# A change to a kernel

A Trainium2 kernel in raw Bass. Each change is traced through the code before it is run; then its result is given, and at the end why.

## The inputs

From the reference program:

~~~python
D_MODEL = 1024
BATCH = 1
SEQ = 256
DEPTH = 1
CHUNK = 64
N_META = 16
Q_BLOCK = 128
EPS = 1e-6
GLA_HEADS = 4
GLA_DK = 64
GLA_DV = 128
GLA_GATE_RANK = 16
GLA_TAU = 16.0
GLA_QK = GLA_HEADS * GLA_DK
GLA_VW = GLA_HEADS * GLA_DV
MLA_HEADS = 4
MLA_Q_RANK = 256
MLA_KV_RANK = 128
MLA_NOPE = 128
MLA_ROPE = 64
MLA_V = 128
MLA_OUT = MLA_HEADS * MLA_V
ROPE_BASE = 10000.0
D_MIX = GLA_VW + MLA_OUT
IN_WIDTHS = (GLA_QK, GLA_QK, GLA_VW, GLA_VW, GLA_GATE_RANK, MLA_Q_RANK, MLA_KV_RANK, MLA_ROPE)
D_IN = sum(IN_WIDTHS)
N_GROUPS = 8
EXPERTS_PER_GROUP = 8
N_EXPERTS = N_GROUPS * EXPERTS_PER_GROUP
TOP_K = 2
D_EXPERT = 512
MOE_BLOCK = 128
DEPTH_2 = 2
N_MEM = 256
N_MIXERS = 2
D_MIX_2 = D_MODEL
XA_HEADS = 4
XA_HEAD_DIM = D_MODEL // 16
D_XA = XA_HEADS * XA_HEAD_DIM
D_TOK = D_MIX_2 - D_XA
CONV_WIDTH = 3
ML_HEADS = 4
ML_HEAD_DIM = D_TOK // ML_HEADS
ML_CHUNK = 64
QK_CONV_WIDTH = 4
D_FF = 256 * int(math.ceil(8 * D_MODEL / 3 / 256))
LN_EPS = 1e-5
def setup_inputs(seed=0):
    out = dict(first_inputs(seed))
    for name, value in second_inputs(seed + 1).items():
        if name != "x":
            out[name + "_2"] = value
    return out
def setup_inputs(seed=0):
    import zlib
    import numpy as np
    out = dict(_drawn_inputs(seed))
    spreads = {}
    factors = {'gla_out_norm': 17.936,
     'mla_q_norm': 5.203,
     'mla_kv_norm': 6.314,
     'router_group_b': 33.719,
     'router_expert_b': 21.985,
     'head_norm_g_2': 29.938,
     'gla_b_a': 3.688,
     'ffn_norm': 7.242}
    for name, (base, spread) in spreads.items():
        noise = np.random.default_rng([zlib.crc32(name.encode()), seed]).standard_normal(out[name].shape)
        drawn = base * np.exp(spread * noise) if base else spread * noise
        out[name] = __import__('jax').numpy.asarray(drawn.astype(out[name].dtype))
    for name, factor in factors.items():
        out[name] = (out[name] * factor).astype(out[name].dtype)
    return out
~~~

## The kernel

This version passes the check below. Parts that the changes do not touch are left out, as marked.

~~~python
import numpy as np
from contextlib import ExitStack
import concourse.bass as bass
from concourse import mybir
F32 = mybir.dt.float32
I32 = mybir.dt.int32
ALU = mybir.AluOpType
ACT = mybir.ActivationFunctionType
AX = mybir.AxisListType
P = 128
D = 1024
KD = D // P
S = 256
TT = S // P
META = 16
L = S + META
# ... lines 17 to 21 left out
GH, DK, DV = 4, 64, 128
RANK, TAU = 16, 16.0
# ... lines 24 to 28 left out
NG, EG, NE, DE = 8, 8, 64, 512
# ... lines 30 to 37 left out
SLOTS = 8
XCHUNKS = 3 * NE
XH, XD = 4, 64
NM = 256
# ... lines 42 to 85 left out
V_ROUTE = counts("h0", "h1", "u0", "u1", "ut0", "ut1", "gexp", "dexp", "hot", "cmp", "table")
class Front:
    def __init__(self, K, M, E, Y):
        self.K, self.M, self.E, self.Y, self.nc, self.ps, self.dram = K, M, E, Y, K.nc, K.ps, K.dram
        sem = K.sem
        self.ld = {n: sem("f_ld_" + n) for n in ("x0", "x1", "small", "params", "a", "lat", "k", "q", "v", "r", "out", "mem", "kv")}
        self.made, self.shown, self.masked = sem("f_made"), sem("f_shown"), sem("f_masked")
        self.turned, self.proj, self.gla, self.mla, self.mem, self.route = (
            sem("f_" + n) for n in ("turned", "proj", "gla", "mla", "mem", "route"))
        self.a_norm, self.a_proj, self.a_gla, self.a_mla, self.a_mem, self.a_route = (
            sem("f_a_" + n) for n in ("norm", "proj", "gla", "mla", "mem", "route"))
        self.v_u, self.v_ut, self.v_gla, self.v_mla, self.v_route = (sem("f_v_" + n) for n in ("u", "ut", "gla", "mla", "route"))
    def sync(self, sp):
        K, M, Y, ld, dram = self.K, self.M, self.Y, self.ld, self.dram
        w_in = dram["w_in"][0].rearrange("(k p) n -> p k n", p=P)
        wqb = dram["mla_w_qb"][0].rearrange("(k p) (h n) -> k p h n", p=P, h=MH)
        def params(dst, src):
            sp.dma_start(dst, src).then_inc(ld["params"], 16)
        for t in range(TT):
            sp.dma_start(K.h[:, t, :], dram["x"][0, t * P:(t + 1) * P, :]).then_inc(ld[f"x{t}"], 16)
        sp.dma_start(M.Wa[:, :, 0:ROPE], w_in[:, :, C_KR:C_KR + ROPE]).then_inc(ld["a"], 16)
        sp.dma_start(M.Wa[:, :, ROPE:ROPE + RANK], w_in[:, :, C_A:C_A + RANK]).then_inc(ld["a"], 16)
        sp.dma_start(M.Wlat[:, :, :], w_in[:, :, C_QL:C_QL + QR + KVR]).then_inc(ld["lat"], 16)
        sp.dma_start(M.Wk[:, :, :], w_in[:, :, C_K:C_K + GH * DK]).then_inc(ld["k"], 16)
        sp.dma_start(M.Wq[:, :, :], w_in[:, :, C_Q:C_Q + GH * DK]).then_inc(ld["q"], 16)
        sp.dma_start(M.Wv[:, :, :], w_in[:, :, C_V:C_V + GH * DV]).then_inc(ld["v"], 16)
# ... lines 112 to 118 left out
        for half in range(2):
            lo = half * ROPE
            for dst, src in ((slice(META, L), slice(0, S)), (slice(0, META), slice(S, L))):
                params(M.cos[lo:lo + ROPE, dst], dram["rope_cos"][:, src])
                params(M.sin[lo:lo + HR, dst], dram["rope_sin"][HR:ROPE, src])
                params(M.sin[lo + HR:lo + ROPE, dst], dram["rope_sin"][0:HR, src])
        sp.dma_start(M.Wr[:, :, :], w_in[:, :, C_R:C_R + GH * DV]).then_inc(ld["r"], 16)
# ... lines 126 to 129 left out
        params(M.fng[:, :], dram["ffn_norm"][0].rearrange("(p k) -> p k", k=KD))
        sp.wait_ge(self.turned, 4)
        sp.dma_start(Y.mem[:, :, :], dram["mem_2"][0].rearrange("(t p) d -> p t d", p=P)).then_inc(ld["mem"], 16)
        sp.dma_start(K.wout[:, :, :], dram["w_out"][0].rearrange("(k p) n -> p k n", p=P)).then_inc(ld["out"], 16)
# ... lines 134 to 150 stand in the diff
        uS = M.uT
        us = M.uT[:, :, META:L]
        def group(o, lhs, rhs):
            for k in range(KD):
                i = pe.matmul(o, lhs(k), rhs(k), start=(k == 0), stop=(k == KD - 1))
            return i
# ... lines 157 to 167 left out
        pe.wait_ge(ld["a"], 32)
        pe.wait_ge(self.v_ut, 5)
        group(ps[0:ROPE + RANK, 5, 0:L], lambda k: M.Wa[:, k, :], lambda k: uS[:, k, :]).then_inc(self.proj, 1)
        pe.wait_ge(ld["lat"], 16)
        group(ps[:, 6, 0:L], lambda k: M.Wlat[:, k, QR:QR + KVR], lambda k: uS[:, k, :]).then_inc(self.proj, 1)
        for m in range(2):
            i = group(ps[:, 7, m * S:(m + 1) * S], lambda k: M.Wlat[:, k, m * P:(m + 1) * P], lambda k: us[:, k, :])
        i.then_inc(self.proj, 1)
        pe.wait_ge(ld["small"], 112)
# ... lines 177 to 180 left out
        pe.wait_ge(ld["k"], 16)
        for pair in range(2):
            group(ps[:, 2 + pair, 0:L], lambda k: M.Wk[:, k, pair * P:(pair + 1) * P], lambda k: uS[:, k, :]).then_inc(self.proj, 1)
# ... lines 184 to 190 left out
        pe.wait_ge(ld["q"], 16)
# ... lines 192 to 195 left out
        pe.wait_ge(ld["v"], 16)
        group(ps[:, 1, :], lambda k: us[:, k, 0:P], lambda k: M.Wv[:, k, :]).then_inc(self.proj, 1)
        pe.wait_ge(ld["params"], 16 * N_PARAMS)
# ... lines 199 to 204 left out
        group(ps[:, 2, :], lambda k: us[:, k, P:S], lambda k: M.Wv[:, k, :]).then_inc(self.proj, 1)
# ... lines 206 to 244 left out
        pe.wait_ge(ld["mem"], 16)
        for t in range(TT):
            pe.wait_ge(self.a_mla, A_MLA["qn"] if t == 0 else A_MLA["vv"])
            for k in range(KD):
                i = pe.transpose(ps[:, 4 + 2 * t + k // 4, (k % 4) * P:(k % 4 + 1) * P], Y.mem[:, t, k * P:(k + 1) * P], K.ident[:, :])
            i.then_inc(self.mem, 1)
        pe.wait_ge(ld["r"], 16)
        for n in range(2):
            pe.wait_ge(self.a_mem, 2)
            for hh in (2 * n, 2 * n + 1):
                i = group(ps[:, 4 + n, (hh % 2) * S:(hh % 2 + 1) * S], lambda k: M.Wr[:, k, hh * P:(hh + 1) * P], lambda k: us[:, k, :])
            i.then_inc(self.proj, 1)
        pe.wait_ge(self.a_gla, A_GLA["kem"])
        for n, (b, lo) in enumerate(((3, 0), (3, S), (0, 0), (0, S))):
            for hh in range(GH):
                pair, par = divmod(hh, 2)
                o = ps[64 * par:64 * (par + 1), b, lo + pair * P:lo + (pair + 1) * P]
                cols = slice(pair * P + 64 * par, pair * P + 64 * (par + 1))
# ... lines 263 to 276 left out
                if hh % 2:
                    i.then_inc(self.mla, 1)
        pe.wait_ge(self.a_mem, 4)
        scores(0, lambda hh: (6 + hh // 2, (hh % 2) * S), META + P)
# ... lines 281 to 296 stand in the diff
            for hh in range(GH):
                pair, par = divmod(hh, 2)
                o = lambda a, z: ps[:, 3 * (hh // 2), (hh % 2) * S + a:(hh % 2) * S + z]
                pe.matmul(o(t * P, (t + 1) * P), M.v[:, t, hh * DV:(hh + 1) * DV], M.att[:, t, hh, :], start=True, stop=False)
                for c in (2 * t, 2 * t + 1):
                    i = pe.matmul(o(c * CH, (c + 1) * CH), M.st[:, c, pair, :], M.qz[:, pair, par, c * CH:(c + 1) * CH],
# ... lines 303 to 327 left out
        pe.wait_ge(ld["out"], 16)
# ... lines 329 to 334 left out
        pe.wait_ge(self.a_mla, A_MLA["y"])
        for t in range(TT):
            for n in range(2):
                for k in range(4, KD):
# ... lines 339 to 369 stand in the diff
        pe.matmul(ps[0:1, 7, 0:OVER_QUADS * QUAD], K.ones[0:NE, 0:1], M.cmp[:, :], start=True, stop=True).then_inc(self.route, 1)
    def scalar(self, a):
        K, M, Y, ps, ld, dram = self.K, self.M, self.Y, self.ps, self.ld, self.dram
        def copy(dst, src, sem, **kw):
            a.activation(dst, src, ACT.Copy, **kw).then_inc(sem, 1)
        two = lambda b, n: ps[:, b:b + 2, 0:n]
        for dst, src in ((M.hM[:, :], dram["meta_tokens"]), (M.mixg[:, :], dram["mix_norm"][0].rearrange("(k p) -> p k", p=P)),
# ... lines 377 to 380 left out
            a.dma_start(dst, src, allow_slow_non_contiguous=True).then_inc(ld["small"], 16)
# ... lines 382 to 386 left out
        for t in range(TT):
            a.wait_ge(ld[f"x{t}"], 16)
            K.ac(a, a.activation(M.junk[:, :], K.h[:, t, :], ACT.Square, scale=D ** -0.5, accum_out=M.ss[:, t:t + 1]))
            inverse_root(M.rs[:, t:t + 1], M.ss[:, t:t + 1], P).then_inc(self.a_norm, 1)
        a.wait_ge(ld["small"], 112)
        K.ac(a, a.activation(M.junk[0:META, :], M.hM[:, :], ACT.Square, scale=D ** -0.5, accum_out=M.ssM[:, :]))
# ... lines 393 to 396 left out
        a.wait_ge(self.proj, PROJ["kv"])
# ... lines 398 to 434 left out
        for half in range(2):
            r = slice(64 * half, 64 * (half + 1))
            copy(M.ke_t[r, :, half, :], ps[r, 3, :].rearrange("p (t n) -> p t n", t=TT), self.a_gla)
# ... lines 438 to 441 left out
        for t in range(TT):
            a.wait_ge(self.mem, t + 1)
            for b in range(2):
                copy(Y.memT[:, 4 * b:4 * b + 4, t * P:(t + 1) * P], ps[:, 4 + 2 * t + b, :].rearrange("p (k n) -> p k n", k=4), self.a_mem)
# ... lines 446 to 449 left out
        for qt in range(TT):
            for hh in range(MH):
# ... lines 452 to 454 left out
                src = ps[:, 6 + hh // 2, (hh % 2) * S:(hh % 2) * S + META + P] if qt == 0 else ps[:, (1, 2, 4, 5)[hh], 0:L]
                a.activation(M.sc[:, n, 0:src.shape[1]], src, ACT.Exp, bias=M.mx[:, n:n + 1], scale=SCALE,
# ... lines 457 to 466 left out
        copy(M.pTb[:, :, :], ps[:, 2, :].rearrange("p (h t) -> p h t", h=MH), self.a_mla)
        copy(M.pTm[:, :, P:S], ps[0:META, 4, :].rearrange("p (h t) -> p h t", h=MH), self.a_mla)
        for n in range(2):
            a.wait_ge(self.gla, GLA["on0"] + n)
# ... lines 471 to 497 stand in the diff
        G8 = lambda ap, n: ap.unsqueeze(2).broadcast_to([P, TT, n])
        natural = lambda t, b: ps[:, 2 * t + b, :].rearrange("p (k n) -> p k n", k=4)
        v.memset(K.ones4[:, :], 1.0)
        v.memset(K.eps[:, 1:2], LN_EPS)
# ... lines 502 to 529 left out
        v.wait_ge(ld["params"], 16 * N_PARAMS)
# ... lines 531 to 550 left out
        for par in range(2):
# ... lines 552 to 595 left out
        for t in range(TT):
            v.wait_ge(self.route, ROUTE["h0"] + t)
            v.tensor_tensor(K.h[:, t, :], K.h[:, t, :], ps[:, 4 + 2 * t:6 + 2 * t, :].rearrange("p b n -> p (b n)"),
                            ALU.add).then_inc(self.v_route, 1)
        for t in range(TT):
            v.wait_ge(self.a_route, t + 1)
            v.tensor_scalar(K.u[:, t, :].rearrange("p (k n) -> p k n", k=KD), K.h[:, t, :].rearrange("p (n k) -> p k n", k=KD),
                            M.rs[:, t:t + 1], None, ALU.mult).then_inc(self.v_route, 1)
        for t in range(TT):
# ... lines 605 to 609 left out
            i.then_inc(self.v_route, 1)
# ... lines 611 to 615 left out
        v.tensor_tensor(M.ge8[:, :, :], gl, G8(M.t0[:, :], NG), ALU.subtract).then_inc(self.v_route, 1)
# ... lines 617 to 630 left out
        v.tensor_tensor(M.ee[:, :], M.m2[:, :], M.m1[:, :], ALU.subtract).then_inc(self.v_route, 1)
# ... lines 632 to 636 left out
        v.tensor_tensor(M.hot[:, :, :], M.x1[:, :, :], M.x2[:, :, :], ALU.add).then_inc(self.v_route, 1)
# ... lines 638 to 662 left out
    def bounds(self, v):
        K, M, ps = self.K, self.M, self.ps
# ... lines 665 to 668 left out
        v.tensor_scalar(M.cmp[:, :], K.iota[0:NE, 0:OVER_QUADS * QUAD], M.ecol[:, 0:1], None, ALU.is_ge).then_inc(self.v_route, 1)
    def table(self, v):
        K, M, ps = self.K, self.M, self.ps
        v.wait_ge(self.route, ROUTE["be"])
        v.tensor_scalar(K.table[:, 0:OVER_QUADS * QUAD], ps[0:1, 7, 0:OVER_QUADS * QUAD], float(NE - 1), None, ALU.min)
        v.tensor_copy(K.table[:, OVER_QUADS * QUAD:OVER_QUADS * QUAD + 1], M.ends[0:1, NE - 1:NE]).then_inc(self.v_route, 1)
    def gpsimd(self, g):
        K, M = self.K, self.M
# ... lines 677 to 693 left out
        K.pc(g, g.affine_select(out=K.earlier[:, :], in_=K.ones[:, :], compare_op=ALU.is_gt, fill=0.0, base=0, pattern=[[1, P]],
                                channel_multiplier=-1))
# ... lines 696 to 720 left out
class Experts:
    def __init__(self, K, E, N, X, front):
        sem = K.sem
        self.front = front
        self.K, self.E, self.N, self.X, self.nc, self.ps = K, E, N, X, K.nc, K.ps
        self.spent = sem("e_spent")
        (self.select, self.x_mm, self.x_out, self.mix_mm, self.mix_out, self.gate_out, self.hid, self.h_mm, self.h_out, self.y_out,
         self.c_mm, self.summed) = (sem("e_" + n) for n in ("select", "x_mm", "x_out", "mix_mm", "mix_out", "gate_out", "hid", "h_mm",
                                                            "h_out", "y_out", "c_mm", "summed"))
        self.ld_ln, self.ln_mm, self.ln_out, self.ld_rows = sem("e_ld_ln"), sem("e_ln_mm"), sem("e_ln_out"), sem("e_ld_rows")
        self.o_arrived = [sem("o_arrived0"), sem("o_arrived1")]
        (self.o_gate_mm, self.o_up_mm, self.o_done, self.o_select, self.o_x_mm, self.o_x_out, self.o_mix_out, self.o_gate, self.o_hid,
         self.o_h_mm, self.o_h_out, self.o_y, self.o_c_mm, self.o_chain, self.o_reuse, self.o_summed) = (
            sem("o_" + n) for n in ("gate_mm", "up_mm", "done", "select", "x_mm", "x_out", "mix_out", "gate", "hid", "h_mm", "h_out",
                                    "y", "c_mm", "chain", "reuse", "summed"))
    def over(self, eng):
        n = OVER_QUADS * QUAD
        eng.wait_ge(self.front.v_route, V_ROUTE["table"])
        return eng.value_load(self.K.table[0:1, n:n + 1], min_val=0, max_val=OVER_BLOCKS)
    def sync(self, sp):
        K, E = self.K, self.E
        src = [K.dram["expert_w_" + kind][0].rearrange("e (p k) n -> e p (k n)", p=P) for kind in ("gate", "up", "down")]
# ... lines 743 to 759 left out
    def tensor(self, pe):
        K, E, N, ps = self.K, self.E, self.N, self.ps
# ... lines 762 to 771 left out
        def into(b, slot0, x):
            for k in range(KD):
                for j in range(QUAD):
                    i = pe.matmul(ps[SLOT * j:SLOT * (j + 1), b, :], E.xT[:, x, k, SLOT * j:SLOT * (j + 1)],
                                  E.W[:, slot0 + j, k * DE:(k + 1) * DE], start=(k == 0), stop=(k == KD - 1))
            return i
        def out_of(slot0):
            for f in range(4):
                for c in range(2):
                    for j in range(QUAD):
                        i = pe.matmul(ps[SLOT * j:SLOT * (j + 1), 2 + c, :], E.hT[:, f, SLOT * j:SLOT * (j + 1)],
                                      E.W[:, slot0 + j, f * D + c * 512:f * D + (c + 1) * 512], start=(f == 0), stop=(f == 3))
            return i
        def turn_hid():
            for f in range(4):
                i = pe.transpose(ps[:, 0, f * P:(f + 1) * P], E.hid[:, f::4], K.ident[:, :])
            return i
        def combine(x, t):
            for c in range(2):
                i = pe.matmul(ps[:, 6 - 2 * t + c, :], E.mixT[:, x, t, :], E.y[:, c * 512:(c + 1) * 512], start=True, stop=True)
            return i
        def pick(q):
# ... lines 794 to 797 left out
            if q:
                pe.wait_ge(self.mix_out, q)
# ... lines 800 to 803 left out
        pick(0)
        self.front.blocks(pe)
        for q in range(QUADS):
            at = 3 * QUAD * q
            pe.wait_ge(self.x_out, 2 * q + 2)
            if q == 0:
                pe.wait_ge(self.mix_out, 1)
            wait_four(at)
# ... lines 812 to 817 stand in the diff
                pe.transpose(ps[:, 7, 0:104], N.lnr[:, :], K.ident[0:104, 0:104])
                pe.transpose(ps[:, 7, 104:170], N.cqr[:, :], K.ident[0:66, 0:66]).then_inc(self.ln_mm, 1)
            wait_four(at + QUAD)
            into(1, (at + QUAD) % SLOTS, q % 2).then_inc(self.spent, QUAD)
            pe.wait_ge(self.hid, q + 1)
            turn_hid().then_inc(self.h_mm, 1)
            pe.wait_ge(self.h_out, q + 1)
            wait_four(at + 2 * QUAD)
            out_of((at + 2 * QUAD) % SLOTS).then_inc(self.spent, QUAD)
            if q == 0:
# ... lines 828 to 833 stand in the diff
            combine(q % 2, 1).then_inc(self.c_mm, 1)
            if q == OVER_AT - 1:
                x = q % 2
                used = self.over(pe)
# ... lines 838 to 855 left out
    def scalar(self, a):
        K, E, N, ps, dram = self.K, self.E, self.N, self.ps, self.K.dram
        def mix_copy(x):
            return a.activation(E.mixT[:, x, :, :], ps[:, 6, 0:TT * P].rearrange("p (t n) -> p t n", t=TT), ACT.Copy)
# ... lines 860 to 878 stand in the diff
                a.activation(N.lnT[:, :], ps[:, 7, 0:170], ACT.Copy).then_inc(self.ln_out, 1)
            a.wait_ge(self.h_mm, q + 1)
            a.activation(E.hT[:, :, :], ps[:, 0, :].rearrange("p (f n) -> p f n", f=4), ACT.Copy).then_inc(self.h_out, 1)
            if q == QUADS - 1:
                a.activation(N.warm[:, :], K.eps[:, 3:4], ACT.Sqrt)
            a.wait_ge(self.spent, at + 3 * QUAD)
            a.activation(E.y[:, :], ps[:, 2:4, :].rearrange("p b n -> p (b n)"), ACT.Copy).then_inc(self.y_out, 1)
            if q == OVER_AT - 1:
                x = q % 2
                used = self.over(a)
                with a.Fori(0, OVER_QUADS) as o:
                    with a.If(used > o * QUAD):
# ... lines 891 to 895 left out
                        a.activation(E.hT[:, :, :], ps[:, 0, :].rearrange("p (f n) -> p f n", f=4), ACT.Copy).then_inc(self.o_h_out, 1)
                        a.wait_ge(self.o_done, o + 1)
                        a.wait_ge(self.o_mix_out, o + 1)
                        a.activation(E.y[:, :], ps[:, 2:4, :].rearrange("p b n -> p (b n)"), ACT.Copy).then_inc(self.o_y, 1)
    def vector(self, v):
        K, E, N, ps = self.K, self.E, self.N, self.ps
        def hots(slot):
            for t in range(TT):
                for n in range(2):
                    v.tensor_scalar(E.one[:, n, t, :], K.iota[:, :], slot(n, t), K.gate[:, n, t:t + 1], ALU.is_equal, ALU.mult)
                    i = v.tensor_scalar(E.one[:, 2 + n, t, :], K.iota[:, :], slot(n, t), None, ALU.is_equal)
            return i
        def blend():
            v.tensor_tensor(E.mix[:, :, :], E.one[:, 0, :, :], E.one[:, 1, :, :], ALU.add)
            return v.tensor_tensor(E.pick[:, :, :], E.one[:, 2, :, :], E.one[:, 3, :, :], ALU.add)
        def gathered(x, b):
            return v.tensor_tensor(E.xT[:, x, 4 * b:4 * b + 4, :], ps[:, 4 + b, :].rearrange("p (k n) -> p k n", k=4),
# ... lines 913 to 929 left out
        for q in range(QUADS):
# ... lines 931 to 935 left out
            v.tensor_tensor(E.hid[:, :], E.act[:, :], ps[:, 1, :], ALU.mult).then_inc(self.hid, 1)
# ... lines 937 to 941 left out
            if q == OVER_AT - 1:
                x = q % 2
                used = self.over(v)
                with v.Fori(0, OVER_QUADS) as o:
                    with v.If(used > o * QUAD):
# ... lines 947 to 956 left out
                        v.tensor_tensor(E.hid[:, :], E.act[:, :], ps[:, 1, :], ALU.mult).then_inc(self.o_hid, 1)
# ... lines 958 to 981 left out
def whole(K, M, E, N, X, Y, out):
    nc, ps, sem, dram, h = K.nc, K.ps, K.sem, K.dram, K.h
# ... lines 984 to 992 left out
    front = Front(K, M, E, Y)
# ... lines 994 to 1004 left out
    E, QE = CW - 1, QW - 1
# ... lines 1006 to 1017 left out
    with nc.Block() as block:
        @block.sync
        def _(sp):
            def load(i, dst, src):
# ... lines 1022 to 1025 left out
                sp.dma_start(dst, src).then_inc(arrived[i % RING], 16)
# ... lines 1027 to 1055 left out
        def _(pe):
# ... lines 1057 to 1144 left out
            def group(i, bank):
                wait_chunk(pe, i)
                for f2 in range(2):
                    for k in range(KD):
                        mm = pe.matmul(ps[:, bank, f2 * S:(f2 + 1) * S], w8(i)[:, k, f2 * P:(f2 + 1) * P], N.xT[:, k, :],
                                       start=(k == 0), stop=(k == KD - 1))
                mm.then_inc(s["spent"], 1)
# ... lines 1152 to 1223 left out
            def lstm():
# ... lines 1225 to 1270 left out
                PART = [(0, 1, 0), (2, 1, 64), (3, 4, 0), (5, 4, 64)]
# ... lines 1272 to 1274 left out
                for st in range(TT):
                    for hh in range(HH):
                        o = ps[:, 4 + hh // 2, (hh % 2) * S:(hh % 2 + 1) * S] if st == 0 else ps[:, 6, hh * P:(hh + 1) * P]
                        A, B, lo = PART[hh]
# ... lines 1279 to 1321 left out
        def _(a):
# ... lines 1323 to 1334 left out
            def spread(j, t):
                a.wait_ge(s["turned"], 4 * j + 2 * t + 2)
                for k in range(4):
                    src = ps[:, 2 * t + 1, k * P:(k + 1) * P]
# ... lines 1339 to 1346 left out
            def ffn(n, j, first=False):
# ... lines 1348 to 1352 left out
                def keep(c):
                    base = 4 if c % 2 == 0 else 0
                    a.wait_ge(s["lone"], NFC * n + c + 1)
                    a.activation(N.p1[:, c % 2, :, :], ps[:, base, 0:FC].rearrange("p (w t) -> p w t", w=2), ACT.Copy).then_inc(s["kept"], 1)
                keep(0)
                keep(1)
                for c in range(NFC):
                    a.wait_ge(s["post"], NFC * n + c + 1)
                    if c >= 2:
                        a.wait_ge(s["hid"], NFC * n + c - 1)
# ... lines 1363 to 1368 left out
                a.activation(N.pd[:, :], ps[:, DB[1], :], ACT.Copy).then_inc(s["kept"], 1)
# ... lines 1370 to 1376 left out
            def p_out(q):
                a.wait_ge(q["xt_mm"], 1)
                a.activation(X.xpT[:, :, :, :].rearrange("p n m t -> p (n m t)"), ps[:, 4:8, :].rearrange("p b n -> p (b n)"),
                             ACT.Copy).then_inc(q["xt_out"], 1)
            def conv():
                def gate(g):
                    a.wait_ge(s["spent"], AT_CONV + 2 * g + 2)
                    a.activation(X.cg[:, 2 * g:2 * g + 2, :], ps[:, (1 + 2 * g) % 4, :].rearrange("p (j t) -> p j t", j=2),
                                 ACT.Copy).then_inc(cs["gate"], 1)
# ... lines 1386 to 1393 left out
            def lstm():
# ... lines 1395 to 1406 left out
                for n, i in enumerate((1, 4, 7, 10)):
                    a.activation(X.qkh[:, n, :], X.cv[64:128, i, :], ACT.Copy).then_inc(ls["silu"], 1)
# ... lines 1409 to 1423 left out
            for t in range(TT):
                a.wait_ge(moe.summed, TT * (QUADS - 1) + t + 1)
                K.ac(a, a.activation(N.junk[:, :], h[:, t, :], ACT.Square, accum_out=N.ss[:, t:t + 1]))
                a.activation(N.root[:, t:t + 1], N.ss[:, t:t + 1], ACT.Sqrt, bias=K.eps[:, 0:1], scale=1.0 / D).then_inc(s["sumsq"], 1)
# ... lines 1428 to 1436 left out
        def _(v):
# ... lines 1438 to 1454 left out
            def spread(j, t):
                v.wait_ge(s["turned"], 4 * j + 2 * t + 1)
                for k in range(4):
                    src = ps[:, 2 * t, k * P:(k + 1) * P]
# ... lines 1459 to 1483 left out
            def merged(n, j, scale, last):
# ... lines 1485 to 1491 left out
                v.wait_ge(s["kept"], (NFC + 1) * (n + 1))
# ... lines 1493 to 1567 left out
            def ffn(n, j, again=False):
                at = AT_FFN[n]
                def post(cc):
# ... lines 1571 to 1573 left out
                    if cc >= 2:
                        v.wait_ge(s["act"], NFC * n + cc - 1)
                        v.wait_ge(s["hid"], NFC * n + cc - 1)
# ... lines 1577 to 1580 left out
                    v.wait_ge(s["kept"], (NFC + 1) * n + cc + 1)
                    one = N.p1[:, cc % 2, :, :]
# ... lines 1583 to 1592 left out
                def hidden(cc):
                    v.wait_ge(s["act"], NFC * n + cc + 1)
                    v.tensor_tensor(N.hT[:, cc, :, :], N.act[:, cc % 2, :, :], N.cb[:, cc % 2, :, 1, :], ALU.mult).then_inc(s["hid"], 1)
                def hidden_sums(cc):
                    v.wait_ge(s["hid"], NFC * n + cc + 1)
# ... lines 1598 to 1628 left out
            def queries(q, bank, at):
                v.wait_ge(s["spent"], at + 1)
                src = ps[:, bank, :].rearrange("p (j t) -> p j t", j=2)
                v.tensor_copy(X.qx[:, 0::2, :], src[0:64, :, :]).then_inc(q["qx"], 1)
                v.tensor_copy(X.qx[:, 1::2, :], src[64:128, :, :]).then_inc(q["qx"], 1)
# ... lines 1634 to 1643 left out
            def turned_out(q):
                v.wait_ge(q["xy_mm"], 1)
                v.tensor_copy(X.mixT[:, 6:8, :], ps[:, 5, :].rearrange("p (m t) -> p m t", m=2)).then_inc(q["xy_out"], 1)
# ... lines 1647 to 1676 left out
            def lstm():
# ... lines 1678 to 1702 left out
                def values(n):
                    v.wait_ge(s["spent"], at + 8 + n)
                    for t in range(TT):
                        lo = n * FC
                        while lo < (n + 1) * FC:
                            hh, off = divmod(lo, HD)
                            m = min(HD - off, (n + 1) * FC - lo)
                            i = v.tensor_copy(X.va[:, t, hh, off:off + m], ps[:, n, t * FC + lo - n * FC:t * FC + lo - n * FC + m])
                            lo += m
                    i.then_inc(ls["va"], 1)
# ... lines 1713 to 1800 left out
def place(nc, into, prefix, at, end, **shapes):
    for name, (shape, dt) in shapes.items():
        into.tiles[name] = nc.alloc_sbuf_tensor_at(prefix + name, list(shape), dt, offset=at)
        at += -(-int(np.prod(shape[1:])) * 4 // 32) * 32
        assert at <= end, (name, at - end)
    return at
def f(*shape):
    return (shape, F32)
def network(nc, dram, out):
    K = Kit()
    K.nc, K.dram = nc, dram
    with ExitStack() as ctx:
        K.sem = lambda name: ctx.enter_context(nc.semaphore(name))
        K.vc, K.ac, K.pc = Chain(K.sem("v_chain")), Chain(K.sem("a_chain")), Chain(K.sem("p_chain"))
        K.ps = ctx.enter_context(nc.psum_tensor("banks", [P, 8, 512], F32))
# ... lines 1816 to 1818 left out
        end = base + size
        c0 = place(nc, K, "c_", base, end, ident=f(P, P), ones=f(P, P), earlier=f(P, P), iota=f(P, P), iota_i=((P, P), I32), eps=f(P, 4),
                   iotaq=f(P, QUADS), h=f(P, TT, D), ones4=f(HH, S))
        c1 = place(nc, K, "c_", c0, end, memk=f(64, 2, XH, NM))
        at = place(nc, K, "c_", c1, end, memv=f(P, 2, TT, XH * XD))
        N, E, M, X, Y = Kit(), Kit(), Kit(), Kit(), Kit()
        at = place(nc, N, "n_", at, end, lnT=f(P, 170), stats=f(P, TT, 2, 6), mv=f(P, TT, 2), root=f(P, TT), ss=f(P, TT), warm=f(P, 1))
        at = place(nc, K, "k_", at, end, gate=f(P, 2, TT), slot=f(P, 2, TT), slotq=f(P, QUADS, 2 * TT),
                   table=((1, OVER_QUADS * QUAD + 1), I32))
        work = place(nc, E, "e_", at, end, fng=f(P, KD))
        A = end - SLOTS * 16384
        T = [A + n * 16384 for n in range(SLOTS)]
        place(nc, E, "e_", A, end, W=f(P, SLOTS, 4 * D))
        place(nc, X, "x_", A, T[4], ring=f(P, RING, KD * FC))
        low = place(nc, K, "k_", work, A, u=f(P, TT, D))
        E.arrived = [K.sem(f"e_arrived{n}") for n in range(SLOTS)]
        M.fng = E.fng
        place(nc, M, "p_", T[0], T[1], Wk=f(P, KD, GH * DK), Wq=f(P, KD, GH * DK))
        place(nc, M, "p_", T[1], T[2], Wa=f(P, KD, ROPE + RANK), Wlat=f(P, KD, QR + KVR))
        place(nc, M, "p_", T[2], T[3], Wv=f(P, KD, GH * DV))
        place(nc, M, "p_", T[3], T[4], Wr=f(P, KD, GH * DV))
        place(nc, K, "k_", T[4], T[6], wout=f(P, KD, D))
        place(nc, M, "p_", T[6], end, hM=f(META, D), uM=f(META, D), uT=f(P, KD, L), qT=f(P, 2, S), kT=f(P, 2, L), gx=f(P, 2, L), ge=f(P, 2, L),
              gl=f(P, 2, L), gb=f(P, 2, L), keep=f(P, 2, L))
        place(nc, M, "q_", T[0], T[1], kn=f(P, MH, L), qn=f(P, MH, S), qr=f(P, 2, S), vv=f(P, TT, MH * MV))
# ... lines 1844 to 1850 stand in the diff
        place(nc, M, "p_", c1, c1 + 4096, sqkv=f(P, L), krS=f(ROPE, L), rt=f(ROPE, L))
        w0 = place(nc, M, "w_", low, A, v=f(P, TT, GH * DV), qz=f(P, 2, 2, S))
        w1 = place(nc, M, "w_", w0, A, wqn=f(P, 2, MH, NOPE))
        w2 = place(nc, M, "w_", w1, A, vM=f(P, GH * DV), kem=f(P, 2, 4, 2 * META))
        w3 = place(nc, M, "w_", w2, A, wqr=f(P, 2, MH, ROPE), wqs=f(P, 2, MH, ROPE), wkvb=f(P, 1024), cos=f(P, L), sin=f(P, L), qlT=f(P, 2, S),
                   kvT=f(P, L))
        w4 = place(nc, M, "w_", w3, A, wr=f(P, KD, NG + NE), br=f(P, NG + NE))
        k0 = max(w4, low + 31 * 1024)
        w4 = place(nc, M, "w_", k0, A, ke=f(P, 2, L), krz=f(P, 2, L))
        w5 = place(nc, M, "w_", w4, A, wa2=f(RANK, GH * DK), late=f(1, P), inv128=f(P, P), inv256=f(P, P),
# ... lines 1861 to 1866 stand in the diff
        place(nc, M, "q_", k0, w4, junk2=f(P, D))
        place(nc, M, "p_", w5, A, rtq=f(P, 2, S))
        place(nc, M, "r_", w2, w3, lg=f(P, TT, NG + NE), t0=f(P, TT), t1=f(P, TT), ge8=f(P, TT, NG), tmp8=f(P, TT, EG),
              gh=f(P, TT, NG), gp=f(P, TT), e64=f(P, TT, NE), sel=f(P, TT, EG), m1=f(P, TT), m2=f(P, TT), h1=f(P, TT, EG),
              h2=f(P, TT, EG), ee=f(P, TT), x1=f(P, TT, NE), x2=f(P, TT, NE), hot=f(P, TT, NE), cnt=f(P, NE),
# ... lines 1872 to 1880 stand in the diff
        place(nc, X, "x_", n1, A - 4096, mixT=f(P, KD, S), qx=f(XD, XH, S), xo=f(P, TT, XH * XD),
              og=f(P, TT, TOK), room=f(P, 3, 512), xmx=f(P, TT * XH), xsum=f(P, TT * XH), wgate=f(P, KD, 2 * HH), bg=f(HH, 2), hg=f(P, TOK), fx=f(HH, S), fe=f(HH, S),
              ar=f(HH, S), Mr=f(HH, S), em=f(HH, S), col=f(P, 16), den=f(P, TT * HH, 1), hst=f(P, 8, 6), hmv=f(P, 8, 2), hrs=f(P, 8))
        place(nc, X, "x_", n1, A - 4096, act=f(P, 2, 4, P), cb=f(P, 2, 4, 2, P), us=f(P, 3, 2, P), xs=f(P, 4, 4, P), p1=f(P, 2, 2, P))
        place(nc, X, "x_", n1 + 4096, A - 4096, ud=f(P, 3, 512), pd=f(P, 512))
        place(nc, X, "x_", T[4], end, sums=f(P, SUMS, 4, 512), hT=f(P, NFC, 4, P), hs=f(P, 4, 4, P))
        place(nc, X, "x_", T[4], end, xp=f(P, TT * XH, NM), xpT=f(P, TT * XH, 2, P), pad=f(P, 12, S + QW - 1), cv=f(P, 12, S),
              qkh=f(64, 4, S), rowsel=f(HH, HH, P), wt=f(P, TT, HH, S), va=f(P, TT, HH, HD + 1))
        N.xT, N.b, N.act, N.hT, N.cb, N.us, N.xs, N.ud, N.sums, N.hs, N.p1, N.pd = X.xT, X.b, X.act, X.hT, X.cb, X.us, X.xs, X.ud, X.sums, X.hs, X.p1, X.pd
        X.hh = X.pad[:, :, :].rearrange("p i t -> p (i t)")[:, 0:TT * TOK].rearrange("p (t n) -> p t n", t=TT)
        X.cg = X.wt[:, :, :, :].rearrange("p a b t -> p (a b) t")[:, 0:6, :]
        N.junk = X.xp[:, 0:4, :].rearrange("p n m -> p (n m)")
        whole(K, M, E, N, X, Y, out)
_INS = ['x', 'meta_tokens', 'mix_norm', 'w_in', 'gla_w_a2', 'gla_b_a', 'gla_out_norm', 'mla_q_norm', 'mla_w_qb',
        'mla_kv_norm', 'mla_w_kvb', 'w_out', 'ffn_norm', 'router_group_w', 'router_group_b', 'router_expert_w',
        'router_expert_b', 'expert_w_gate', 'expert_w_up', 'expert_w_down', 'final_norm', 'mem_2', 'ln_g_2', 'ln_b_2',
        'ffn_w_gate_2', 'ffn_w_up_2', 'ffn_w_down_2', 'w_kv_mem_2', 'w_out_2', 'w_in_conv_2', 'conv_w_2', 'w_in_mlstm_2',
# ... lines 1898 to 1904 left out
def kernel(**inputs):
# ... lines 1906 to 1910 left out
    dram = {name: nc.dram_tensor("in_" + name, a.shape, mybir.dt.from_np(a.dtype), kind="ExternalInput").ap()
            for name, a in arrays.items()}
    out = nc.dram_tensor("out_x", (S, D), F32, kind="ExternalOutput").ap()
# ... lines 1914 to 1916 left out
~~~

## The check

Each version is built for the chip and then run in the instruction-level simulator with its race detector on. The run must end, and the outputs must be finite and agree with the reference within bounds. A version can fail by a data race, a semaphore race, a deadlock, NaN or inf, wrong values, a read of memory that it has not written, or a refusal by the build. The simulator fills memory that was never written with NaN and refuses most reads of bytes that still belong to an earlier tile. The race detector takes semaphore waits and drains, with what follows from them, as order. Queue order serves between TensorE's matmuls and transposes, except in the row-tile case below; on another engine it does not order a compute instruction's write after an earlier compute instruction's read, whatever the distance. It also counts as data races, when nothing orders them, two engines on one PSUM bank and 32-partition quadrant, reads included; two matmuls from different row tiles of one tiling mode into one bank and quadrant; and two Pool instructions in which different Q7 cores both read or both write the same 16 partitions, the cores being counted from each operand's start partition. A wait on an engine's compute instruction covers its earlier compute instructions. Most reads of SBUF or PSUM bytes last written under another tensor's name are refused, padding included.

## Change 1, to the kernel above

~~~diff
--- before.py
+++ after.py
@@ -134,17 +134,21 @@
         sp.wait_ge(self.proj, PROJ["r"])
         sp.wait_ge(self.v_gla, V_GLA["ke"])
         sp.wait_ge(self.a_gla, A_GLA["dec"])
-        for l in range(2):
-            sp.dma_start(Y.wkv[:, l, :, :], dram["w_kv_mem_2"][l].rearrange("(k p) n -> p k n", p=P)).then_inc(ld["kv"], 16)
+        wkv = [dram["w_kv_mem_2"][l].rearrange("(k p) n -> p k n", p=P) for l in range(2)]
+        sp.dma_start(Y.wkv0[:, :, :], wkv[0]).then_inc(ld["kv"], 16)
+        sp.dma_start(Y.wk10[:, :, :], wkv[1][:, :, 0:P]).then_inc(ld["kv"], 16)
         for c in range(SLOTS):
             if c == 0:
                 sp.wait_ge(self.mla, MLA["o"])
             if c == 3:
                 sp.wait_ge(self.route, ROUTE["h1"])
             if c == 6:
+                sp.wait_ge(self.v_route, V_ROUTE["gexp"])
+                sp.dma_start(Y.wk11[:, :, :], wkv[1][:, :, P:256]).then_inc(ld["kv"], 16)
+                sp.dma_start(Y.wv1[:, :, :], wkv[1][:, :, 256:512]).then_inc(ld["kv"], 16)
                 sp.wait_ge(self.mem, 6)
             if c == 7:
-                sp.wait_ge(self.mem, 10)
+                sp.wait_ge(self.mem, 7)
             sp.dma_start(self.E.W[:, c, :], expert_chunk(K, c)).then_inc(self.E.arrived[c], 16)
     def tensor(self, pe):
         K, M, Y, ps, ld = self.K, self.M, self.Y, self.ps, self.ld
@@ -281,16 +285,13 @@
         pe.wait_ge(self.a_gla, A_GLA["att"])
         pe.wait_ge(self.a_gla, A_GLA["r"])
         scores(1, lambda hh: ((1, 2, 4, 5)[hh], 0), L)
-        def half(n):
-            l, kind, x = n // 4, (n // 2) % 2, n % 2
-            b = n // 2
-            if n % 4 == 0:
+        def keys(x):
+            if x == 0:
                 pe.wait_ge(ld["kv"], 32)
-            if kind == 0:
-                i = group(ps[:, b, x * NM:(x + 1) * NM], lambda k: Y.wkv[:, l, k, x * P:(x + 1) * P], lambda k: Y.memT[:, k, :])
-            else:
-                i = group(ps[:, b, x * 256:(x + 1) * 256], lambda k: Y.memT[:, k, x * P:(x + 1) * P], lambda k: Y.wkv[:, l, k, 256:512])
-            i.then_inc(self.mem, 1)
+            group(ps[:, 0, x * NM:(x + 1) * NM], lambda k: Y.wkv0[:, k, x * P:(x + 1) * P], lambda k: Y.memT[:, k, :]).then_inc(self.mem, 1)
+        def values(x):
+            group(ps[:, 1, x * 256:(x + 1) * 256], lambda k: Y.memT[:, k, x * P:(x + 1) * P], lambda k: Y.wkv0[:, k, 256:512])\
+                .then_inc(self.mem, 1)
         pe.wait_ge(self.masked, 2)
         pe.wait_ge(self.v_gla, V_GLA["st3"])
         for t in range(TT):
@@ -339,31 +340,39 @@
                     i = pe.matmul(ps[:, 4 + 2 * t + n, :], M.yT[:, k, t * P:(t + 1) * P], K.wout[:, k, n * 512:(n + 1) * 512],
                                   start=False, stop=(k == KD - 1))
             i.then_inc(self.route, 1)
-        half(0)
-        half(1)
+        keys(0)
         for t in range(TT):
             pe.wait_ge(self.v_route, V_ROUTE["u0"] + t)
             for k in range(KD):
                 i = pe.transpose(ps[:, 4 + 2 * t + k // 4, (k % 4) * P:(k % 4 + 1) * P], K.u[:, t, k * P:(k + 1) * P], K.ident[:, :])
             i.then_inc(self.route, 1)
-            if t == 0:
-                half(2)
+        keys(1)
         for t in range(TT):
             pe.wait_ge(self.v_route, V_ROUTE["ut0"] + t)
             for k in range(KD):
                 i = pe.matmul(ps[:, 4 + 2 * t, 0:NG + NE], M.rT[:, k, t * P:(t + 1) * P], M.wr[:, k, :], start=(k == 0), stop=(k == KD - 1))
         i.then_inc(self.route, 1)
-        half(3)
-        half(4)
-        half(5)
+        values(0)
         pe.wait_ge(self.v_route, V_ROUTE["hot"])
         pe.matmul(ps[:, 5, 0:NE], K.earlier[:, :], M.hot[:, 0, :], start=True, stop=True)
         pe.matmul(ps[:, 5, NE:2 * NE], K.earlier[:, :], M.hot[:, 1, :], start=True, stop=False)
         pe.matmul(ps[:, 5, NE:2 * NE], K.ones[:, :], M.hot[:, 0, :], start=False, stop=True)
         pe.matmul(ps[:, 5, 2 * NE:3 * NE], K.ones[:, :], M.hot[:, 0, :], start=True, stop=False)
         pe.matmul(ps[:, 5, 2 * NE:3 * NE], K.ones[:, :], M.hot[:, 1, :], start=False, stop=True).then_inc(self.route, 1)
-        half(6)
-        half(7)
+        values(1)
+        group(ps[:, 2, 0:NM], lambda k: Y.wk10[:, k, :], lambda k: Y.memT[:, k, :]).then_inc(self.mem, 1)
+    def late_memory(self, pe, q):
+        Y, ps = self.Y, self.ps
+        if q == 1:
+            pe.wait_ge(self.ld["kv"], 64)
+            for k in range(KD):
+                i = pe.matmul(ps[:, 7, 0:NM], Y.wk11[:, k, :], Y.memT[:, k, :], start=(k == 0), stop=(k == KD - 1))
+        else:
+            for x in range(2):
+                for k in range(KD):
+                    i = pe.matmul(ps[:, 7, x * 256:(x + 1) * 256], Y.memT[:, k, x * P:(x + 1) * P], Y.wv1[:, k, :],
+                                  start=(k == 0), stop=(k == KD - 1))
+        i.then_inc(self.mem, 1)
     def blocks(self, pe):
         K, M, ps = self.K, self.M, self.ps
         pe.wait_ge(self.v_route, V_ROUTE["cmp"])
@@ -471,27 +480,31 @@
             inverse_root(M.rinv[:, 2 * n:2 * n + 2, :], ps[:, 5 + n, :].rearrange("p (h t) -> p h t", h=2), P).then_inc(self.a_gla, 1)
         a.wait_ge(self.mla, MLA["o"])
         copy(M.yT[:, 4:8, :], ps[:, 1:3, :].rearrange("p b (h t) -> p (b h) t", h=2), self.a_mla)
-        def kept(n):
-            l, kind = divmod(n, 2)
-            a.wait_ge(self.mem, 2 + 2 * n + 2)
-            if kind == 0:
-                src = ps[:, n, :].rearrange("p (m t) -> p m t", m=2)
-                a.activation(K.memk[:, l, 0::2, :], src[0:64], ACT.Copy)
-                a.activation(K.memk[:, l, 1::2, :], src[64:128], ACT.Copy)
-            else:
-                a.activation(K.memv[:, l, :, :], ps[:, n, :].rearrange("p (t n) -> p t n", t=TT), ACT.Copy)
         for t in range(TT):
             a.wait_ge(self.v_route, V_ROUTE["h0"] + t)
             K.ac(a, a.activation(M.junk2[:, :], K.h[:, t, :], ACT.Square, scale=D ** -0.5, accum_out=M.ss[:, t:t + 1]))
             inverse_root(M.rs[:, t:t + 1], M.ss[:, t:t + 1], P).then_inc(self.a_route, 1)
-        kept(0)
+        a.wait_ge(self.mem, 4)
+        for par in range(2):
+            a.activation(K.memk[:, 0, par::2, :], ps[64 * par:64 * (par + 1), 0, :].rearrange("p (m t) -> p m t", m=2), ACT.Copy)
         a.wait_ge(self.v_route, V_ROUTE["gexp"])
         a.activation(M.ge8[:, :, :], M.ge8[:, :, :], ACT.Exp).then_inc(self.a_route, 1)
         a.wait_ge(self.v_route, V_ROUTE["dexp"])
         a.activation(M.ee[:, :], M.ee[:, :], ACT.Exp).then_inc(self.a_route, 1)
-        kept(1)
-        kept(2)
-        kept(3)
+        a.wait_ge(self.mem, 6)
+        a.activation(K.memv[:, 0, :, :], ps[:, 1, :].rearrange("p (t n) -> p t n", t=TT), ACT.Copy)
+        a.wait_ge(self.mem, 7)
+        for par in range(2):
+            a.activation(K.memk[:, 1, par, :], ps[64 * par:64 * (par + 1), 2, 0:NM], ACT.Copy)
+    def late_memory_out(self, a, q):
+        K, ps = self.K, self.ps
+        a.wait_ge(self.mem, 7 + q)
+        if q == 1:
+            a.activation(K.memk[:, 1, 2, :], ps[0:64, 7, 0:NM], ACT.Copy)
+            i = a.activation(K.memk[:, 1, 3, :], ps[64:128, 7, 0:NM], ACT.Copy)
+        else:
+            i = a.activation(K.memv[:, 1, :, :], ps[:, 7, :].rearrange("p (t n) -> p t n", t=TT), ACT.Copy)
+        i.then_inc(self.a_mem, 1)
     def vector(self, v):
         K, M, ps, ld = self.K, self.M, self.ps, self.ld
         c = lambda i: K.vc(v, i)
@@ -812,6 +825,8 @@
             into(0, at % SLOTS, q % 2).then_inc(self.spent, QUAD)
             if q < QUADS - 1:
                 pick(q + 1)
+            if q in (1, 2):
+                self.front.late_memory(pe, q)
             if q == 0:
                 pe.wait_ge(self.ld_ln, 80)
                 pe.wait_ge(self.front.v_route, V_ROUTE["table"])
@@ -828,6 +843,8 @@
                 pe.wait_ge(self.ln_out, 1)
             pe.wait_ge(self.y_out, q + 1)
             pe.wait_ge(self.mix_out, min(q + 2, QUADS))
+            if q in (1, 2):
+                pe.wait_ge(self.front.a_mem, 4 + q)
             combine(q % 2, 0).then_inc(self.c_mm, 1)
             if q < QUADS - 1:
                 pe.wait_ge(self.x_out, 2 * q + 4)
@@ -860,19 +877,21 @@
         def mix_out(q):
             a.wait_ge(self.mix_mm, q + 1)
             mix_copy(q % 2).then_inc(self.mix_out, 1)
+        mix_out(0)
         a.dma_start(N.lnr[0:8, :], dram["final_norm"].rearrange("(k p) -> k p", p=P)).then_inc(self.ld_ln, 16)
         a.dma_start(N.lnr[8:56, :], dram["ln_g_2"].rearrange("l i (k p) -> (l i k) p", p=P)).then_inc(self.ld_ln, 16)
         a.dma_start(N.lnr[56:104, :], dram["ln_b_2"].rearrange("l i (k p) -> (l i k) p", p=P)).then_inc(self.ld_ln, 16)
         a.dma_start(N.cqr[0:18, :], dram["conv_w_2"][0].rearrange("j (i p) -> (j i) p", p=P)).then_inc(self.ld_ln, 16)
         a.dma_start(N.cqr[18:66, :], dram["qk_conv_w_2"][0].rearrange("j (i p) -> (j i) p", p=P)).then_inc(self.ld_ln, 16)
-        mix_out(0)
         for q in range(QUADS):
             at = 3 * QUAD * q
             a.wait_ge(self.spent, at + QUAD)
             a.activation(E.act[:, :], ps[:, 0, :], ACT.Silu).then_inc(self.gate_out, 1)
             if q < QUADS - 1:
                 mix_out(q + 1)
-            if q == 1:
+            if q in (1, 2):
+                self.front.late_memory_out(a, q)
+            if q == 3:
                 a.dma_start(N.g[:, :], dram["final_norm"].partition_broadcast(P)).then_inc(self.ld_rows, 16)
             if q == 0:
                 a.wait_ge(self.ln_mm, 1)
@@ -1844,7 +1863,8 @@
         place(nc, M, "q_", T[1], T[2], sc=f(P, TT * MH, L), ke_t=f(P, TT, 2, S), kem_t=f(P, S), vvM=f(META, MH * MV))
         place(nc, M, "q_", T[2], T[3], pTa=f(P, MH, S), pTb=f(P, MH, P), pTm=f(META, MH, S), att=f(P, TT, GH, P))
         place(nc, M, "q_", T[3], T[4], sq=f(P, GH, S), rinv=f(P, GH, S), yT=f(P, KD, S))
-        place(nc, Y, "y_", T[6], end, wkv=f(P, 2, KD, 512))
+        place(nc, Y, "y_", T[6], T[7], wkv0=f(P, KD, 512))
+        place(nc, Y, "y_", T[7], end, wk10=f(P, KD, P))
         place(nc, Y, "y_", work, low, mem=f(P, TT, D))
         place(nc, M, "q_", work, low, st=f(P, NCH, 2, DV))
         place(nc, M, "p_", c0, c1, junk=f(P, D), sqql=f(P, 2, S), alT=f(RANK, L))
@@ -1861,6 +1881,7 @@
                    mixg=f(P, KD), ba=f(P, 2), gg=f(P, GH), qg=f(P, 2), kvg=f(P, 1), ss=f(P, TT), rs=f(P, TT), ssM=f(META, 1), rsM=f(META, 1),
                    dec=f(P, 2, NCH + 1), mx=f(P, TT * MH), rsum=f(P, TT * MH), warm=f(P, 1))
         place(nc, Y, "y_", w5, A, memT=f(P, KD, NM))
+        place(nc, Y, "y_", w5 - 12288, w5, wk11=f(P, KD, P), wv1=f(P, KD, 256))
         place(nc, M, "q_", low, w0, rT=f(P, KD, S))
         place(nc, M, "q_", w0, w1, rg=f(P, GH, S))
         place(nc, M, "p_", k0, w4, rk=f(P, L), rq=f(P, S))
@@ -1872,9 +1893,10 @@
               gtm=f(P, NE, RANKS - 1), nb=f(P, NE), ends=f(P, NE), ecol=f(NE, 1), cmp=f(NE, OVER_QUADS * QUAD), pos=f(P, TT, NE),
               i8=f(P, TT, EG), i8i=((P, TT, EG), I32), i32=f(P, NE, RANKS), i32i=((P, NE, RANKS), I32), e32i=((P, NE), I32),
               e32=f(P, NE), off=f(P, NE))
-        n1 = place(nc, N, "n_", low, A, lnr=f(104, P), cqr=f(66, P))
-        n1 = place(nc, E, "e_", n1, A, one=f(P, 4, TT, P), pick=f(P, TT, P), mix=f(P, TT, P), mixT=f(P, 2, TT, P), act=f(P, DE),
-                   xT=f(P, 2, KD, P), hid=f(P, DE), hT=f(P, 4, P), y=f(P, D))
+        n1 = place(nc, E, "e_", low, A, one=f(P, 4, TT, P), pick=f(P, TT, P), mix=f(P, TT, P), mixT=f(P, 2, TT, P), act=f(P, DE),
+                   xT=f(P, 2, KD, P), hid=f(P, DE), hT=f(P, 4, P))
+        place(nc, N, "n_", n1, A, lnr=f(104, P), cqr=f(66, P))
+        n1 = place(nc, E, "e_", n1, w5 - 12288, y=f(P, D))
         place(nc, N, "n_", A - 4096, A, g=f(P, D))
         n1 = place(nc, X, "x_", low, A, b=f(P, D))
         place(nc, X, "x_", work, low, xT=f(P, KD, S))
~~~

### Trace

1. The diff, hunk by hunk.
- Front.sync: `Y.wkv` (2×16384 B, T6..end) becomes `wkv0` at T6 and `wk10` at T7. `wk11` and `wv1` load after `V_ROUTE["gexp"]`. Chunk 7 waits mem 7 instead of 10.
- Front.tensor: `half(0..7)` on banks 0-3 becomes keys (bank 0), values (bank 1) and a wk10 group (bank 2). `late_memory` uses bank 7 at q=1 and q=2.
- Front.scalar: `kept` becomes inline copies, plus `late_memory_out`, which increments `a_mem`.
- Experts.tensor: calls `late_memory`, and waits `a_mem` 4+q before `combine(q % 2, 0)`.
- Experts.scalar: `mix_out(0)` moves before the five `ld_ln` DMAs. The `N.g` load moves from q=1 to q=3.
- Layout: `wk11`/`wv1` at w5-12288, E tiles down 1024 B to low, and `lnr`/`cqr` sharing bytes with `E.y`.

2. Count `mem`. The memory transposes give 1, 2. keys(0)=3, keys(1)=4, values(0)=5, values(1)=6, wk10 group=7, late q=1 → 8, late q=2 → 9. Chunk 6 overwrites wkv0 (8·512·4 = 16384 B, exactly T6..T7), last read at 6; SP waits 6. Chunk 7 overwrites wk10, last read at 7; SP waits 7. ACT waits 4, 6, 7, then `7 + q` = 8, 9. All match their producers.

3. Count `kv`. Two DMAs give 32, and keys(0) waits 32. Could the third or fourth DMA help fill that 32? They issue after gexp. Vector reaches gexp only after the u transposes and router matmuls, which PE issues behind keys(0)'s wait, so no. `late_memory(1)` waits 64, the full total of four, which is the only value the Trainium skill's DMA page accepts as "all landed". q=2 follows on the same PE queue.

4. `a_mem`: two t by two b copies give 4. The late copies give 5 and 6; PE waits `4 + q` = 5 and 6.

5. Does anything cycle? keys(1) follows the u transposes and needs nothing from gexp. ACT waits mem 4 before the gexp exponential, and keys(1) needs only u1, which rests on `a_route` 2, already given. ACT waits mem 6 after the dexp exponential, so `hot` is not held up. SP waits gexp before chunk 6, and nothing before gexp reads E.W. In the experts, ACT does `mix_out(q+1)` then waits mem 7+q; PE does `pick(q + 1)` then `late_memory`, the same order. No cycle.

6. Banks 0 to 2. PE passed `A_MLA["y"]` before the keys, so ACT's read of banks 1 and 2 into yT is over. Bank 0 is reused where half(0) used it. Each half-bank group finishes before the next group's start flag clears bits, so no sum is lost. The next writers are into(0), into(1) and out_of. At q=0 PE waits `mix_out` 1, and on ACT's stream that copy follows all the memk/memv copies that read these banks, so one wait covers banks 0, 1 and 2.

7. Bank 7. combine(0,0) at q=0 wrote banks 6 and 7, which Vector sums. Does late_memory(1) overwrite bank 7 before that read ends? It follows pick(2), which rewrites banks 4, 5 and 6, so pick must already be held behind the quad 0 sums. `moe.summed` counts once per t, so t=0's banks 6 and 7 come before t=1. The lines inside pick are left out. After late_memory, ACT reads bank 7 and combine waits a_mem, which orders the next write. At q=0 the lnT copy is closed by `ln_out` 1. The overflow block also uses PSUM at q=OVER_AT-1; its lines and OVER_AT are left out.

8. Values. Old memk put rows 0-63 in heads 0,2 and rows 64-127 in heads 1,3, with m as column block. `par::2` keeps that. wk10 (columns 0-127) fills heads 0,1 through `par`; wk11 (128-255) fills heads 2,3; wv1 (256-511) goes to memv[1] by t. Shapes are 64×256 and 128×2×256. Matmuls write at most 512 fp32, and ACT may read PSUM.

9. Space, as offsets from low. v+qz end at 8192, wqn 12288, vM+kem 15360 (w2). w2's group adds 2048+2048+4096+1088+1088+2048+1088 = 13504, so w3 = 28864. wr+br give 31456, k0 = 31744, ke+krz 36096. The last group adds 2560+448, so w5 = 39104. wk11 runs 26816..30912 and wv1 30912..39104, exactly 12288 B.
E tiles: 4096+1024+1024+2048+2048+8192+2048+2048 = 22528. y ends at 26624, under 26816, so the bound assertion holds with 192 B spare.

10. What do wk11/wv1 cover? kvT, wr, br, ke, krz, junk2, ss, rs, warm and part of qlT. The router matmuls are awaited by Vector before gexp. junk2 and ss are ACT's before `a_route` 2, which Vector awaited. rs is read by the u ops, before gexp on Vector. A wait on gexp covers all of these. The bias add is in omitted lines, but lg feeds the ge8 subtraction.

11. Do the r_ tiles reach 26816? Their sum is 5408 + 256(3·RANKS-1) + the cmp bytes. RANKS is not printed. At 8 (256 tokens over 32 slots) with 16 columns in cmp, it is 11360, ending at 26720, clear by 96 B. A larger RANKS would overlap, but that is not shown.

12. lnr/cqr at 22528..23552 fall, on those counts, on i32. Could the DMA land before Vector reads i32? The moved `mix_out(0)` makes ACT wait for mix_mm 1, which follows Vector's first selection from finished slots. Thresholds feed the slots, so those reads come earlier, though the lines are left out. lnr (8+48+48 = 104 rows) and cqr (18+48 = 66) are fully written, and PE waits 80.

13. y over lnr: ACT waits `ln_mm` 1 at q=0 before writing y, so PE's transposes are done. All of y is written before combine reads it, so no stale name is read.

14. Shifted tiles. hT (20480..22528) now covers ends, ecol and cmp. PE waits `V_ROUTE["table"]` before the ln transposes, then turns hid; ACT writes hT after h_mm. That covers both Vector's ends read and PE's cmp read. `one` at low lies over rT, whose matmuls Vector already awaited.

15. `N.g` at A-4096 may overlap memT (39104..47296). At q=3 ACT has passed mem 9, memT's last read. Later X tiles also lie over wk11, wv1 and memT. Their writers are mostly left out; those printed follow the experts, and PE finished those reads at q=2.

16. The riskiest new access is late_memory's write of bank 7 between two combines. It is closed before by pick's reuse of banks 4-6, and after by `pe.wait_ge(self.front.a_mem, 4 + q)`. Next is the late load over rs, br and wr, closed by the gexp wait. No printed line shows a fault. The remaining doubt is in omitted lines: RANKS, OVER_AT and early X writers. The forecast is a pass.

Verdict before the run: it passes the check (chance of passing: 80 in 100).

### Result

The version passed the check. It also gave the right result on a Trainium2 chip.

## Why change 1 passed

A near version failed with a data race:

~~~text
RaceCondition: Single-core race (core 0)
WRITE(n_lnr_197) without proper synchronization with prior op READ(r_i32_184) which is DVE instruction #105, but this WRITE is only synchronized with DVE instructions through #97. The current op is SDMA packets on HWDGE queue of Activation (qActDynamicHW) engines 0,1,2,3,4,5,6,7 (#7 on engine 0).
Prior Instruction I-8873 : DVE TensorTensor wait:S[v_chain]>=46 out=[dt.float32@r_gtm_176_set:[[448, 128], [1, 448]]] in=[dt.float32@r_cnt_175_set:[[64, 128], [1, 64], [0, 7]], dt.float32@r_i32_184_set+1:[[512, 128], [8, 64], [1, 7]]] op=AluOpType.is_gt  update:S[v_chain]++1
[cut]
~~~

From that version to this one:

~~~diff
--- before.py
+++ after.py
@@ -878,4 +878,5 @@
             a.wait_ge(self.mix_mm, q + 1)
             mix_copy(q % 2).then_inc(self.mix_out, 1)
+        mix_out(0)
         a.dma_start(N.lnr[0:8, :], dram["final_norm"].rearrange("(k p) -> k p", p=P)).then_inc(self.ld_ln, 16)
         a.dma_start(N.lnr[8:56, :], dram["ln_g_2"].rearrange("l i (k p) -> (l i k) p", p=P)).then_inc(self.ld_ln, 16)
@@ -883,5 +884,4 @@
         a.dma_start(N.cqr[0:18, :], dram["conv_w_2"][0].rearrange("j (i p) -> (j i) p", p=P)).then_inc(self.ld_ln, 16)
         a.dma_start(N.cqr[18:66, :], dram["qk_conv_w_2"][0].rearrange("j (i p) -> (j i) p", p=P)).then_inc(self.ld_ln, 16)
-        mix_out(0)
         for q in range(QUADS):
             at = 3 * QUAD * q
~~~

The risk was the new home of `lnr` and `cqr`. They left `low` for `n1`, 22528 to 23552 bytes past `low`. With 8 ranks and 16 `cmp` columns (the latter not printed), `i32` spans 21856 to 23904, so both lie inside it. Vector still reads `i32` to build `gtm`.

The five loads go out on ACT's DMA queue, and nothing in them waits for Vector. In the near version they precede `mix_out(0)`. ACT's last ties to Vector were then `dexp` and `a.wait_ge(self.mem, 7)`, behind which PE had waited for `hot`. The message says the same: the write of `n_lnr` is ordered with DVE only through #97, while #105, the `is_gt` into `r_gtm`, reads `r_i32`.

The passing version calls `mix_out(0)` first. Its `a.wait_ge(self.mix_mm, q + 1)` needs PE's first pick, which needs Vector's one-hots from the slots, computed after the rank thresholds. A wait on an engine's compute instruction covers its earlier compute instructions, so #105 is covered. That rule is stated with the check; the message shows the race that results when no such wait precedes the loads. The selection's own waits are left out. The kernel before change 1 also issued the loads first, but its `lnr` lay at `low`, outside `i32`.

The trace in hindsight. Step 12 decided the case: it named `i32` as the bytes under `lnr` and the moved `mix_out(0)` as the order, exactly the pair in the near version's message. The message's `[64, 128], [0, 7]` and row of 512 elements settle step 11's open RANKS as 8; its 16 `cmp` columns remain a guess, and the pass only shows that no harmful overlap was met. Step 7 rested on pick's left-out waits, step 12 on left-out slot lines, step 10 on an omitted bias add, step 15 on unseen X writers. The pass shows no race there in the simulator. Step 10's list leaves out some tiles under `wv1`, such as `inv128` and `mx`.

To carry over. When a tile filled by DMA moves onto bytes of an older phase, find the last reader and the last writer of those bytes on every engine, and check that the queue issuing the DMA has already waited for something that shows those accesses complete.
